# A change to a kernel

A Trainium2 kernel in raw Bass. Each change is traced through the code before it is run; then its result is given, and at the end why.

## The inputs

From the reference program:

~~~python
D_MODEL = 1024
BATCH = 1
SEQ = 512
DEPTH = 2
HEAD_DIM = 64
SSD_WIDTH = D_MODEL // 2
SSD_HEADS = SSD_WIDTH // HEAD_DIM
SSD_GROUPS = 2
SSD_STATE = 128
SSD_CONV = 4
SSD_CHUNK = 128
SSD_CONV_DIM = SSD_WIDTH + 2 * SSD_GROUPS * SSD_STATE
SB_WIDTH = D_MODEL // 4
SB_HEADS = SB_WIDTH // HEAD_DIM
SB_BLOCK = 128
NSA_WIDTH = D_MODEL // 4
NSA_HEADS = NSA_WIDTH // HEAD_DIM
CMP_LEN = 32
CMP_STRIDE = 16
SEL_BLOCK = 64
SEL_TOPK = 16
WINDOW = 512
NSA_QBLOCK = 128
FORCE_SCORE = 1e9
MIX_WIDTH = SSD_WIDTH + SB_WIDTH + NSA_WIDTH
ROT_DIM = HEAD_DIM // 4
ROPE_THETA = 500000.0
PEER_HEADS = 8
N_KEYS = 128
N_EXPERTS = N_KEYS * N_KEYS
PEER_TOPK = 16
PEER_QDIM = 256
PEER_TOKEN_BLOCK = 128
NORM_EPS = 1e-6
IN_SIZES = (SSD_WIDTH, SSD_CONV_DIM, SSD_HEADS, 3 * SB_WIDTH, NSA_WIDTH, 6 * HEAD_DIM, 3 * NSA_HEADS)
IN_DIM = sum(IN_SIZES)
IN_SPLITS = tuple(sum(IN_SIZES[:i + 1]) for i in range(len(IN_SIZES) - 1))
kernel_name = "hybrid_ssd_stickbreak_nsa_peer"
def setup_inputs(seed: int = 0) -> dict:
    key = jax.random.key(seed)
    ks = jax.random.split(key, 24)
    L, D = DEPTH, D_MODEL
    nrm = lambda k, shape, scale: jax.random.normal(k, shape, jnp.float32) * scale
    dt0 = jnp.exp(jax.random.uniform(ks[5], (L, SSD_HEADS), jnp.float32, math.log(1e-3), math.log(1e-1)))
    return {
        "x": nrm(ks[0], (BATCH, SEQ, D), 1.0),
        "norm1_w": 1.0 + nrm(ks[1], (L, D), 0.02),
        "w_in": nrm(ks[2], (L, D, IN_DIM), D ** -0.5),
        "conv_w": nrm(ks[3], (L, SSD_CONV, SSD_CONV_DIM), SSD_CONV ** -0.5),
        "conv_b": nrm(ks[4], (L, SSD_CONV_DIM), 0.02),
        "dt_bias": dt0 + jnp.log(-jnp.expm1(-dt0)),
        "a_log": jnp.log(jax.random.uniform(ks[6], (L, SSD_HEADS), jnp.float32, 1.0, 16.0)),
        "d_skip": 1.0 + nrm(ks[7], (L, SSD_HEADS), 0.02),
        "ssd_norm_w": 1.0 + nrm(ks[8], (L, SSD_WIDTH), 0.02),
        "sb_out_w": 1.0 + nrm(ks[9], (L, SB_WIDTH), 0.02),
        "nsa_q_norm_w": 1.0 + nrm(ks[10], (L, HEAD_DIM), 0.02),
        "nsa_k_norm_w": 1.0 + nrm(ks[11], (L, 3, HEAD_DIM), 0.02),
        "nsa_cmp_pos": nrm(ks[12], (L, 2, CMP_LEN, HEAD_DIM), 0.1),
        "nsa_cmp_w": nrm(ks[13], (L, 2, CMP_LEN * HEAD_DIM, HEAD_DIM), (CMP_LEN * HEAD_DIM) ** -0.5),
        "nsa_out_w": 1.0 + nrm(ks[14], (L, NSA_WIDTH), 0.02),
        "w_out": nrm(ks[15], (L, MIX_WIDTH, D), MIX_WIDTH ** -0.5),
        "norm2_w": 1.0 + nrm(ks[16], (L, D), 0.02),
        "peer_w_q": nrm(ks[17], (L, D, PEER_HEADS * PEER_QDIM), D ** -0.5),
        "peer_sub_keys": nrm(ks[18], (L, 2, N_KEYS, PEER_QDIM // 2), (PEER_QDIM // 2) ** -0.5),
        "peer_u": nrm(ks[19], (L, N_EXPERTS, D), D ** -0.5),
        "peer_v": nrm(ks[20], (L, N_EXPERTS, D), (PEER_HEADS * PEER_TOPK) ** -0.5),
    }
def setup_inputs(seed=0):
    import zlib
    import numpy as np
    out = dict(_drawn_inputs(seed))
    spreads = {}
    factors = {'conv_b': 2.833,
     'd_skip': 6.479,
     'ssd_norm_w': 3.981,
     'sb_out_w': 5.266,
     'nsa_q_norm_w': 5.759,
     'nsa_k_norm_w': 6.968,
     'nsa_out_w': 5.031,
     'norm2_w': 8.0}
    for name, (base, spread) in spreads.items():
        noise = np.random.default_rng([zlib.crc32(name.encode()), seed]).standard_normal(out[name].shape)
        drawn = base * np.exp(spread * noise) if base else spread * noise
        out[name] = __import__('jax').numpy.asarray(drawn.astype(out[name].dtype))
    for name, factor in factors.items():
        out[name] = (out[name] * factor).astype(out[name].dtype)
    return out
~~~

## The kernel

This version passes the check below. Parts that the changes do not touch are left out, as marked.

~~~python
from contextlib import ExitStack
import numpy as np
import concourse.bass as bass
from concourse import mybir
DEPTH, SEQ, D, P = 2, 512, 1024, 128
BLOCKS = SEQ // P
KT = D // P
HD = 64
SSD_W, SSD_H, SSD_N, TAPS = 512, 8, 128, 4
SB_H, NSA_H = 4, 4
CMP_LEN, CMP_STRIDE, CMP_PAD = 32, 16, 32
PEER_H, TOPK, KEYS = 8, 16, 128
EXPERTS = KEYS * KEYS
SLOTS = PEER_H * TOPK
EPS = 1e-6
NEG = -1e30
SCALE = HD ** -0.5
Z0, XS0, BM0, CM0, DT0, SBQ0, SBK0, SBV0, NQ0, KV0, GATE0 = 0, 512, 1024, 1280, 1536, 1544, 1800, 2056, 2312, 2568, 2952
KC, VC, KS, VS, KW, VW = (KV0 + HD * i for i in range(6))
VBW = 256 + 2 * HD + 12 + 8
# ... lines 21 to 25 left out
PAIR = 2 * P
# ... lines 27 to 38 left out
VECTOR_SUMS = [0, *(int(n) for n in np.cumsum(BY_VECTOR))]
CONST, PARAM = {}, {}
def packed(pieces, table):
    at, parts = 0, []
    for name, piece in pieces.items():
        piece = np.asarray(piece, np.float32)
        table[name] = (at, at + piece.shape[-1])
        at += piece.shape[-1]
        parts.append(piece)
    return np.ascontiguousarray(np.concatenate(parts, -1))
def constants():
    i = np.arange(P)
    row, col = i[:, None], i[None, :]
    last = np.arange(CMP_PAD) * CMP_STRIDE + CMP_LEN - 1
    token = np.arange(SEQ).reshape(BLOCKS, P).T
    visible = np.broadcast_to(last[None, None, None, :] <= token[:, :, None, None], (P, BLOCKS, NSA_H, CMP_PAD)).reshape(P, -1)
    inv = np.float32(500000.0) ** (-np.arange(0, 16, 2, dtype=np.float32) / np.float32(16))
    angle = (np.arange(SEQ, dtype=np.float32)[:, None] * inv[None, :]).astype(np.float32)
    rope = np.concatenate([np.cos(angle), np.sin(angle)], 1).reshape(BLOCKS, P, 16)
    return packed({
# ... lines 59 to 61 left out
        "ones": np.ones((P, 1)),
        "neg_ones": -np.ones((P, 1)),
        "later": np.where(row > col, NEG, 0.0),
        "stay": row < col,
        "stay_neg": np.where(row < col, 0.0, NEG),
        "causal_neg": np.where(col <= row, 0.0, NEG),
# ... lines 68 to 74 stand in the diff
def by_dim(v):
    return v.reshape(KT, P).T
def parameters(a):
    out = []
    for l in range(DEPTH):
        wide = lambda v: np.broadcast_to(v.reshape(1, -1), (P, v.size))
        k = a["nsa_k_norm_w"][l]
        out.append(packed({
            "conv_w": a["conv_w"][l].reshape(TAPS, KT, P).transpose(2, 1, 0).reshape(P, -1),
            "conv_b": by_dim(a["conv_b"][l]),
            "pos": np.concatenate([a["nsa_cmp_pos"][l, 1].T, a["nsa_cmp_pos"][l, 0].T], 0),
            "keys": a["peer_sub_keys"][l].transpose(2, 0, 1).reshape(P, -1),
            "n1w": by_dim(a["norm1_w"][l]),
            "catw": by_dim(np.concatenate([a["ssd_norm_w"][l], a["sb_out_w"][l], a["nsa_out_w"][l]])),
            "n2w": by_dim(a["norm2_w"][l]),
            "dtb": wide(a["dt_bias"][l]), "alog": wide(a["a_log"][l]), "dskip": wide(a["d_skip"][l]),
            "qkw": wide(np.concatenate([k[0], k[1], k[2]] + [a["nsa_q_norm_w"][l]] * NSA_H)),
            "n2w_wide": wide(a["norm2_w"][l]),
        }, PARAM))
    return np.stack(out)
def weight_slots(a):
    out = np.zeros((DEPTH, W_SLOTS, P, KT, 256), np.float32)
    for l in range(DEPTH):
# ... lines 98 to 104 left out
        out[l, S_VB + 1, :, :, 0:VBW - 256] = np.concatenate([cut(VS, HD), cut(VW, HD), cut(GATE0, 12), cut(DT0, 8)], 2)
        out[l, S_NA] = np.concatenate([cut(VC, HD), cut(KC, HD), cut(KS, HD), cut(KW, HD)], 2)
        out[l, S_NA + 1] = cut(NQ0, 256)
        cw = a["nsa_cmp_w"][l].reshape(2, CMP_LEN, HD, HD).transpose(0, 2, 1, 3).reshape(2, HD, -1)
        out[l, S_CMP] = np.concatenate([cw[1], cw[0]], 0).reshape(P, KT, 256)
# ... lines 110 to 118 left out
def phases():
    head = [("n1a", 0, .3), ("n1b", 0, 0), ("n1c", 0, .3), ("n1t0", 1.8, 0), ("n1t1", 1.8, 0), ("n1e0", 0, 1.3), ("n1e1", 0, 1.3)]
    for j in range(18):
        head.append((f"u{j}", 3.45, 0))
        if 2 <= j < 10:
            head.append((f"cv{j - 2}", 0, 1.5))
        if 3 <= j < 11:
# ... lines 126 to 132 stand in the diff
    cmp_ = [("cz", 0, 1.2)] + [(f"cm{i}", 1.7, 0) for i in range(4)]
# ... lines 134 to 145 stand in the diff
            tail += [(f"r{k}b", 0, 2.2), (f"r{k}c", 0, 2.6)]
    tail += [("g0", 0, .4), ("g1", 0, 0), ("g2", 0, 1.2)]
    return head + middle + cmp_ + att + tail
PHASES = phases()
ORDER = {name: i for i, (name, *_) in enumerate(PHASES)}
assert len(ORDER) == len(PHASES)
def slots():
    work = np.array([max(cost) + .5 for _, *cost in PHASES])
    at, out = ORDER["r0"], []
    for part, lo, hi in ((work[:at], TRUNK_AT, ROUTE_AT), (work[at:], ROUTE_AT, DONE_AT)):
# ... lines 156 to 164 stand in the diff
    ALU, ACT, AX = mybir.AluOpType, mybir.ActivationFunctionType, mybir.AxisListType
    V, S, T, G = nc.vector, nc.scalar, nc.tensor, nc.gpsimd
    ctx = ExitStack()
    with ctx:
        def sb(name, shape, dt=fp32):
            return ctx.enter_context(nc.sbuf_tensor(name, shape, dt))
        consts = sb("consts", [P, max(hi for _, hi in CONST.values())])
        few = PARAM["n2w_wide"][0]
        params, n2w_wide = sb("params", [P, few]), sb("n2w_wide", [P, D])
        def const(name):
            lo, hi = CONST[name]
            return consts[:, lo:hi]
# ... lines 177 to 179 left out
        ident, iota16 = const("ident"), const("iota")
        X = sb("X", [P, BLOCKS, D])
# ... lines 182 to 184 left out
        h2 = sb("h2", [P, D])
        u_rows, v_rows = sb("u_rows", [P, U_RING, D]), sb("v_rows", [P, V_RING, D])
# ... lines 187 to 193 left out
        state, tail = sb("state", [P, SSD_W]), sb("tail", [P, KT, TAPS - 1])
        sm = {n: sb("sm_" + n, [P, c]) for n, c in dict(
            ss1=2, rs1=2, ss5=2, rs5=2, ss2=2, rs2=2, ss3=2, rs3=2, ss4=2, rs4=2, ssq=12, rsq=12, ssc=1, rsc=1,
            dtp=16, dta=16, dt=16, ea=8, dtA=16, acs=48, nacs=16, ed=48, sg=24, mx=16, nm=16, sums=16, coef=16,
# ... lines 198 to 201 left out
        sizes = dict(xin=KT * (PAIR + TAPS - 1), xbc=2048, zs=1024, sbqT=512, nA=1024, gd=40, nqT=512, xs_tm=1024, b_tm=512, decay=1024,
                     mix=2048, stick=896 * 3, tmp_y=512)
        arena = sb("arena", [P, sum(sizes.values())])
# ... lines 205 to 214 left out
        x_dt, x_dec = pairs(part("xin", 1024)), pairs(part("xin", 1024, 1024))
        xbc = part("xbc", 2048).rearrange("p (i t) -> p i t", i=KT)
        zs = pairs(part("zs", 1024))
# ... lines 218 to 223 left out
        decay = part("decay", 1024)
# ... lines 225 to 227 left out
        mix = pairs(part("mix", 2048))
# ... lines 229 to 233 left out
        tmp_o, junk_o = part("stick", 512, 2048), part("tmp_y", 512)
        cmp_z = part("xbc", 1024).rearrange("p (j c) -> p j c", j=CMP_LEN)
        rep, v_bd = part("xbc", 256, 1024), part("xbc", 256, 1280)
        kn, kbd, k2, kn2 = (part("xbc", n, 1536 + o) for n, o in ((HD, 0), (HD, 64), (128, 128), (HD, 256)))
# ... lines 238 to 255 left out
        def sig(name):
            if name not in sems:
                sems[name] = ctx.enter_context(nc.semaphore(name))
            return sems[name]
# ... lines 260 to 269 left out
        def full(ins, name):
            return ins.then_inc(sig(f"bank{placed[name][0]}_full"), 1)
# ... lines 272 to 275 left out
        def freed(ins, name):
            return ins.then_inc(sig(f"bank{placed[name][0]}_free"), 1)
# ... lines 278 to 281 left out
        def made(ins, name):
            given[name] = given.get(name, 0) + 1
            return ins.then_inc(sig(name), 1)
        def nth(n, name, k):
            return n * PER[name] + k
        class InOrder:
            def __init__(self, eng, name):
                self.eng, self.sem, self.n = eng, sig(name), 0
            def put(self, ins):
                self.n += 1
                ins.then_inc(self.sem, 1)
# ... lines 293 to 312 left out
        quarter = [slice(b * 256, (b + 1) * 256) for b in range(4)]
# ... lines 314 to 324 left out
        def tensor_tracks(pe, n):
# ... lines 326 to 356 left out
            def head():
                for b in range(2):
                    yield f"n1t{b}"
                    if n == 0 and b == 0:
                        pe.wait_ge(sig("consts_in"), 16)
                        pe.wait_ge(sig("x_in0"), 16)
                    turned("h", b, X[:, 2 * p + b], lambda k: ("diag1", 0), "n1e")
                for j, (what, *at_u) in enumerate(UNITS):
                    yield f"u{j}"
                    if j == 0:
                        for b in range(2):
                            for half in range(2):
                                wait_freed(pe, f"{n}.h{b}{half}")
                    if what == "f":
                        features("f", at_u[0], UNIT_SLOT[j], f"u{j + 1}")
                    elif what == "sv":
                        tokens(f"sv{at_u[0]}", at_u[0], UNIT_SLOT[j], f"u{j + 1}")
                    elif what == "kv":
                        tokens(f"kv{at_u[0]}", at_u[0], UNIT_SLOT[j], f"u{j + 1}", VBW - 256)
                    else:
                        tokens(f"{what}{at_u[0]}{at_u[1]}", at_u[0], UNIT_SLOT[j], f"u{j + 1}")
            def ssd():
                yield "dt3"
                pe.wait_ge(sig("dtA"), nth(n, "dtA", 1))
# ... lines 381 to 383 left out
                for b in range(2):
                    yield f"xt{b}"
                    if b == 0:
                        pe.wait_ge(sig("xbc"), nth(n, "xbc", 8))
# ... lines 388 to 395 left out
                for b in range(2):
# ... lines 397 to 420 left out
                    pe.wait_ge(sig("x_dt"), nth(n, "x_dt", b + 1))
# ... lines 422 to 425 left out
                    if 2 * p + b < BLOCKS - 1:
                        out = take(pe, f"{n}.st{b}", f"ys{b}")
                        wait_freed(pe, f"{n}.bt{b}")
                        pe.wait_ge(sig("x_dec"), nth(n, "x_dec", b + 1))
# ... lines 430 to 447 left out
            def stick_r():
                last_kb = 2 * p + 1
                wide = lambda kb: P if kb == last_kb else PAIR
                for h in range(SB_H):
                    yield f"sr{h}"
                    pe.wait_ge(sig("softplus"), nth(n, "softplus", h + 1))
# ... lines 454 to 483 left out
            def keys():
                for b in range(2):
                    yield f"nt{b}"
                    if b == 0:
                        pe.wait_ge(sig("roped"), nth(n, "roped", 1))
                    out = take(pe, f"{n}.nt{b}", f"ne{b}")
                    T.transpose(out[:, blk[0]], nA[:, b, 256:384], ident)
                    T.transpose(out[:, blk[1]], nA[:, b, 384:512], ident)
                    for i in range(2):
                        last = T.transpose(out[:, blk[2 + i]], twice[:, b, i], ident)
                    full(last, f"{n}.nt{b}")
                out = take(pe, f"{n}.kc", "ne1")
                for b in range(2):
                    last = T.transpose(out[:, blk[b]], nA[:, b, 0:128], ident)
                full(last, f"{n}.kc")
            def compressed():
                weights = w_ring[:, (n * W_SLOTS + S_CMP) % W_RING].rearrange("p (j e) -> p j e", j=CMP_LEN)
                for i in range(4):
                    yield f"cm{i}"
                    if i == 0:
                        wait_slot(S_CMP)
                        pe.wait_ge(sig("cmp_z"), nth(n, "cmp_z", 1))
# ... lines 506 to 522 left out
                pe.wait_ge(sig("k2"), nth(n, "k2", 1))
# ... lines 524 to 537 left out
                pe.wait_ge(sig("cmp_p"), nth(n, "cmp_p", 1))
# ... lines 539 to 547 left out
            def attention():
                for k in range(ATT + 5):
                    yield f"t{k}"
                    if k < ATT:
                        b, i = divmod(k, 2 * NSA_H)
                        br, h = divmod(i, NSA_H)
                        base, width = 64 * (h % 2), (2 * p + b + 1) * P
# ... lines 555 to 578 left out
            def out_():
                for b in range(2):
                    yield f"mt{b}"
                    turned("mt", b, mix[:, b], lambda k: ("diag2", 2) if k < 4 else ("diag3", 4) if k < 6 else ("diag4", 6), "me")
# ... lines 583 to 589 left out
                for b in range(2):
                    yield f"n2t{b}"
                    turned("n", b, X[:, 2 * p + b], lambda k: ("diag5", 0), "n2e")
                for k in range(2 * PEER_H + 2):
# ... lines 594 to 600 left out
                    if k >= 2:
# ... lines 602 to 604 left out
                        for b in range(2):
                            last = T.matmul(out[:, blk[b]], qT[m % 2][:, blk[b]], param("keys")[:, m % 2 * P:(m % 2 + 1) * P],
                                            start=True, stop=True)
                        full(last, f"{n}.sc{m}")
            return [head(), ssd(), stick_z(), stick_r(), stick_o(), keys(), compressed(), attention(), out_()]
        def tensor_program(pe):
            run = Phases(tensor_tracks(pe, 0))
            run.upto(len(PHASES) - 1)
            for s in range(GATHERS + LAG):
# ... lines 614 to 618 left out
                if t >= 0 and not BY_VECTOR[t]:
# ... lines 620 to 624 left out
                    for half in range(2):
                        at_h = slice(half * 512, (half + 1) * 512)
# ... lines 627 to 630 left out
                    run.upto(phase_after(n, s))
        def scalar_tracks(act, n, chain):
            l, p = divmod(n, PAIRS)
            here = slice(p * PAIR, (p + 1) * PAIR)
            def copy(dst, src, **k):
# ... lines 636 to 641 stand in the diff
                yield "n1a"
                if n == 0:
                    act.wait_ge(sig("consts_in"), 16)
                    act.wait_ge(sig("x_in0"), 16)
                elif l:
                    act.wait_ge(sig("x_done"), 2 * (n - 1))
# ... lines 648 to 656 stand in the diff
                    yield f"u{j + 1}"
                    if what == "f":
                        m = at_u[0]
                        name = f"{n}.f{m}"
                        bank = wait_full(act, name)
                        if m < 8:
                            freed(copy(xin[:, m, TAPS - 1:], bank[:, 0:PAIR]), name)
                        elif m < 10:
                            freed(copy(sbqT[:, m - 8], bank[:, 0:PAIR], scale=SCALE), name)
                        else:
                            freed(copy(sbkT[:, m - 10, here], bank[:, 0:PAIR]), name)
                    elif what == "z":
# ... lines 669 to 671 left out
                        freed(S.activation(zs[:, b, quarter[i]], bank[:, 0:256], ACT.Silu), name)
# ... lines 673 to 682 left out
                    else:
# ... lines 684 to 686 left out
                        freed(copy(nA[:, b, quarter[i]], bank[:, 0:256]), name)
            def conv():
                for i in range(KT):
                    yield f"cs{i}"
                    if i == 0 and n == 0:
                        act.wait_ge(sig("params_in"), 16)
                    act.wait_ge(sig("conv"), nth(n, "conv", i + 1))
                    made(S.activation(xbc[:, i], xbc[:, i], ACT.Silu, bias=param("conv_b")[:, i:i + 1]), "xbc")
            def ssd():
                yield "dt1"
                act.wait_ge(sig("dtp"), nth(n, "dtp", 1))
                chain(S.activation(sm["dta"][:], sm["dtp"][:], ACT.Abs))
                chain(S.activation(sm["dta"][:], sm["dta"][:], ACT.Exp, scale=-1.0))
                S.activation(sm["sg"][:].rearrange("p (b g) -> p b g", b=2), gd[:, :, 0:12], ACT.Exp, scale=-1.0)
                S.activation(sm["ea"][:], param("alog"), ACT.Exp)
                made(S.activation(sm["dta"][:], sm["dta"][:], ACT.Ln, bias=1.0), "dt_log")
                yield "dt5"
                act.wait_ge(sig("acs"), nth(n, "acs", 1))
                made(S.activation(sm["ed"][:], sm["acs"][:], ACT.Exp), "ed")
                for b in range(2):
                    yield f"xe{b}"
                    if b == 0:
                        act.wait_ge(sig("sqq"), nth(n, "sqq", 1))
# ... lines 710 to 713 left out
                for b in range(2):
                    for g_ in range(2):
# ... lines 716 to 719 left out
                        for h in range(4):
                            at_h = 4 * g_ + h
                            last = S.activation(decay[:, at_h * P:(at_h + 1) * P], bank[:, h * P:(h + 1) * P], ACT.Exp,
                                                bias=sm["nacs"][:, 8 * b + at_h:8 * b + at_h + 1])
                        freed(last, f"{n}.l{b}{g_}")
# ... lines 725 to 731 stand in the diff
                    if h >= 2:
                        wait_full(act, f"{n}.sr{h - 2}{p}")
                    at_g = []
                    for i, group in enumerate(groups(p)):
                        width = group[1][1] + group[1][2]
                        bank = wait_full(act, f"{n}.sz{h}{i}")
                        dst = plus[h % 2][:, 512 * i:512 * i + width]
                        at_g.append((dst, chain.put(S.activation(dst, bank[:, 0:width], ACT.Abs))))
                    for i, (dst, k) in enumerate(at_g):
                        chain.upto(k)
                        at_g[i] = dst, chain.put(S.activation(dst, dst, ACT.Exp, scale=-1.0))
                    for dst, k in at_g:
                        chain.upto(k)
                        last = S.activation(dst, dst, ACT.Ln, bias=1.0)
                    made(last, "sb_ln")
            def stick_e():
                for h in range(SB_H):
                    yield f"se{h}"
                    if h:
                        wait_full(act, f"{n}.so{h - 1}")
                    for i, group in enumerate(groups(p)):
                        width = group[1][1] + group[1][2]
                        bank = wait_full(act, f"{n}.sr{h}{i}")
                        freed(S.activation(wT[:, 512 * i:512 * i + width], bank[:, 0:width], ACT.Exp), f"{n}.sr{h}{i}")
            def stick_w():
                for h in range(SB_H):
                    yield f"sw{h}"
                    bank = wait_full(act, f"{n}.so{h}")
                    at_h = SSD_W + h * HD
                    ins = copy(mix[:, :, at_h:at_h + HD], bank[:, 0:2 * HD].rearrange("p (b d) -> p b d", b=2))
                    freed(ins, f"{n}.so{h}")
                yield "y3"
# ... lines 764 to 777 stand in the diff
                    bank = wait_full(act, f"{n}.nt{b}")
                    copy(nqT[:, :, blk[b]], bank[:, 0:256].rearrange("p (a t) -> p a t", a=2), scale=SCALE)
                    freed(copy(nkT[:, :, blk[2 * p + b]], bank[:, 256:512].rearrange("p (a t) -> p a t", a=2)), f"{n}.nt{b}")
                if n == 0:
                    act.wait_ge(sig("cache_zero"), 1)
                bank = wait_full(act, f"{n}.kc")
                freed(copy(kcvcT[:, here], bank[:, 0:PAIR]), f"{n}.kc")
            def compressed():
                yield "ke"
                bank = wait_full(act, f"{n}.kt")
                freed(copy(kbd, bank[:, 0:64]), f"{n}.kt")
                yield "ca"
                wait_freed(act, f"{n}.cs")
                made(S.activation(csc, csc, ACT.Exp), "cmp_e")
                yield "ce"
                bank = wait_full(act, f"{n}.cpt")
                freed(copy(cpT, bank[:, 0:256]), f"{n}.cpt")
            def attention():
                for k in range(2, ATT + 5):
                    yield f"t{k}"
                    if k - 2 < ATT:
                        j = k - 2
                        width = (2 * p + j // (2 * NSA_H) + 1) * P
                        act.wait_ge(sig("row_max"), nth(n, "row_max", j + 1))
                        if j == 0:
                            wait_full(act, f"{n}.so{SB_H - 1}")
                        if j >= 2:
                            wait_full(act, f"{n}.p{j - 2}")
                        freed(S.activation(probs[j % 2][:, 0:width], wait_full(act, f"{n}.s{j}")[:, 0:width], ACT.Exp,
                                           bias=sm["nm"][:, j:j + 1], accum_out=sm["sums"][:, j:j + 1]), f"{n}.s{j}")
                    if 0 <= k - 4 < ATT:
                        j = k - 4
                        width = (2 * p + j // (2 * NSA_H) + 1) * P
                        bank = wait_full(act, f"{n}.p{j}")
                        if j >= 2:
                            act.wait_ge(sig("att_o"), nth(n, "att_o", j - 1))
                        freed(copy(probsT[j % 2][:, 0:width], bank[:, 0:width]), f"{n}.p{j}")
            def attended():
# ... lines 816 to 824 stand in the diff
                for b in range(2):
# ... lines 826 to 833 stand in the diff
                for k in range(1, 2 * PEER_H + 3):
                    yield f"r{k}"
                    if k - 1 < 2 * PEER_H:
                        m = k - 1
                        bank = wait_full(act, f"{n}.q{m}")
                        if m >= 2:
                            wait_full(act, f"{n}.sc{m - 2}")
                        freed(copy(qT[m % 2], bank[:, 0:PAIR]), f"{n}.q{m}")
                    if k >= 3:
                        m = k - 3
                        bank = wait_full(act, f"{n}.sc{m}")
                        if m >= 2:
                            act.wait_ge(sig("top"), nth(n, "top", m - 1))
                        freed(copy(sc_s[m % 2].rearrange("p b k -> p (b k)"), bank[:, 0:256]), f"{n}.sc{m}")
# ... lines 848 to 854 stand in the diff
            run.upto(len(PHASES) - 1)
            for s in range(GATHERS + LAG):
                n = s // PER_STEP + 1
                if s % PER_STEP == 0 and n < STEPS:
                    run = Phases(scalar_tracks(act, n, chain))
                if s % TOPK == 0 and 0 < s <= GATHERS:
# ... lines 861 to 864 left out
                    made(S.activation(gel[:, b % 2, at_s:at_s + TOPK], dots[:, b % 2, at_s:at_s + TOPK], ACT.Gelu), "gelu")
                t = s - LAG + DIAG_LEAD
                if 0 <= t < GATHERS and not BY_VECTOR[t]:
# ... lines 868 to 872 left out
                    made(S.activation(diag[:, i % DIAG_RING], ident, ACT.Copy, scale=wgt[:, b % 2, at_t:at_t + 1]), "diag")
                if n < STEPS:
                    run.upto(phase_after(n, s))
        def vector_tracks(dve, n, chain):
            l, p = divmod(n, PAIRS)
            def tt(out, in0, in1, op=ALU.mult):
# ... lines 879 to 884 left out
            def head():
                for b in range(2):
                    yield f"n1e{b}"
                    if b == 0:
                        dve.wait_ge(sig("params_in"), 16 * (l + 1))
                    evacuate("h", b, "n1w")
            def conv():
                for i in range(KT):
                    yield f"cv{i}"
                    tap = lambda t: param("conv_w")[:, i * TAPS + t:i * TAPS + t + 1]
                    wait_freed(dve, f"{n}.f{i}")
                    if i == 0:
                        dve.wait_ge(sig("carry"), nth(n, "carry", 1))
                    chain(V.tensor_scalar(xbc[:, i], xin[:, i, 0:PAIR], tap(0), None, ALU.mult))
                    for t in range(1, TAPS):
                        ins = V.scalar_tensor_tensor(xbc[:, i], xin[:, i, t:t + PAIR], tap(t), xbc[:, i], ALU.mult, ALU.add)
                        if t < TAPS - 1:
                            chain(ins)
                        else:
                            made(ins, "conv")
            heads = lambda t: t.rearrange("p (h d) -> p h d", d=HD)
            g4 = sm["sg"][:].rearrange("p (b h c) -> p c b h", b=2, c=3)
            def ssd():
# ... lines 908 to 913 left out
                dve.wait_ge(sig("dt_log"), nth(n, "dt_log", 1))
                chain(V.scalar_tensor_tensor(sm["dt"][:], sm["dtp"][:], 0.0, sm["dta"][:], ALU.max, ALU.add))
                made(V.scalar_tensor_tensor(by_b("dtA"), by_b("dt"), -1.0, sm["ea"][:].unsqueeze(1).to_broadcast([P, 2, SSD_H]),
                                            ALU.mult, ALU.mult), "dtA")
# ... lines 918 to 921 left out
                freed(V.tensor_copy(sm["acs"][:, 0:32], bank[:, 0:32]), f"{n}.cum")
# ... lines 923 to 926 left out
                for b in range(2):
                    yield f"dm{b}"
                    for g_ in range(2):
# ... lines 930 to 932 left out
                        ins = tt(m, m, bank[:, blk[g_]].unsqueeze(1).to_broadcast([P, 4, P]))
# ... lines 934 to 936 left out
                    dve.wait_ge(sig("xskip"), nth(n, "xskip", b + 1))
                    if p or b:
                        bank = wait_full(dve, f"{n}.yo{b}")
                        dve.wait_ge(sig("ed"), nth(n, "ed", 1))
                        chain(tt(y, y, wait_full(dve, f"{n}.yd{b}")[:], ALU.add))
# ... lines 942 to 944 left out
                    else:
                        freed(tt(y, wait_full(dve, f"{n}.yd{b}")[:], y, ALU.add), f"{n}.yd{b}")
# ... lines 947 to 951 left out
                    if 2 * p + b < BLOCKS - 1:
                        bank = wait_full(dve, f"{n}.st{b}")
                        if p or b:
                            chain(tt(s3, s3, over(sm["ed"][:, 16 + 8 * b:24 + 8 * b], HD)))
                            ins = freed(tt(state[:], bank[:], state[:], ALU.add), f"{n}.st{b}")
                        else:
                            ins = freed(V.tensor_copy(state[:], bank[:]), f"{n}.st{b}")
                        wait_freed(dve, f"{n}.st{b}")
            def stick():
                for h in range(SB_H):
                    yield f"sp{h}"
                    dve.wait_ge(sig("sb_ln"), nth(n, "sb_ln", h + 1))
                    for i, group in enumerate(groups(p)):
                        width = group[1][1] + group[1][2]
# ... lines 966 to 969 left out
                    for b in range(2):
                        at_p = col_of(2 * p + b)
                        ins = tt(plus[h % 2][:, at_p:at_p + P], plus[h % 2][:, at_p:at_p + P], const("stay"))
                    made(ins, "softplus")
            def keys():
# ... lines 975 to 984 left out
                dve.wait_ge(sig("rsq"), nth(n, "rsq", 1))
# ... lines 986 to 998 left out
                for i in range(2):
                    ins = V.tensor_copy(twice[:, :, i].rearrange("p b (a d) -> p b a d", a=2),
                                        seven[:, :, 1 + i].unsqueeze(2).to_broadcast([P, 2, 2, HD]))
                made(ins, "roped")
            def compressed():
# ... lines 1004 to 1009 left out
                for half in range(2):
                    js = slice(CMP_STRIDE * half, CMP_STRIDE * (half + 1))
                    ins = tt(cmp_z[:, js], spread[:, :, half:half + CMP_PAD],
# ... lines 1013 to 1026 left out
                dve.wait_ge(sig("rsc"), nth(n, "rsc", 1))
                chain(V.tensor_scalar(kn, kn, sm["rsc"][:], None, ALU.mult))
# ... lines 1029 to 1038 left out
                dve.wait_ge(sig("cmp_e"), nth(n, "cmp_e", 1))
# ... lines 1040 to 1045 left out
                dve.wait_ge(sig("sgate"), nth(n, "sgate", 1))
                bank = wait_full(dve, f"{n}.oc")
                for b in range(2):
                    ins = tt(heads(nsa_o[:, b]), heads(bank[:, quarter[b]]), over(g4[:, 0, b], HD))
                freed(ins, f"{n}.oc")
            def attention():
                for k in range(1, ATT + 1):
                    yield f"t{k}"
                    j = k - 1
                    width = (2 * p + j // (2 * NSA_H) + 1) * P
                    bank = wait_full(dve, f"{n}.s{j}")
                    chain(V.reduce_max(sm["mx"][:, j:j + 1], bank[:, 0:width], AX.X))
                    made(V.tensor_scalar(sm["nm"][:, j:j + 1], sm["mx"][:, j:j + 1], -1.0, None, ALU.mult), "row_max")
            def attended():
                for b in range(2):
                    yield f"nc{b}"
                    at_b = slice(8 * b, 8 * b + 8)
                    wait_freed(dve, f"{n}.s{8 * b + 7}")
                    chain(V.reciprocal(sm["coef"][:, at_b], sm["sums"][:, at_b]))
                    cf = sm["coef"][:, at_b].rearrange("p (c h) -> p c h", c=2)
                    chain(tt(cf, cf, g4[:, 1:3, b]))
                    dve.wait_ge(sig("att_o"), nth(n, "att_o", 8 * (b + 1)))
                    name = f"{n}.at{b}"
                    wait_freed(dve, f"{n}.oc")
                    freed(tt(heads(tmp_o), heads(banks[BANKS - 1][:]), over(sm["coef"][:, at_b], HD)), name)
                    wait_freed(dve, name)
                    chain(tt(tmp_o[:, 0:256], tmp_o[:, 0:256], nsa_o[:, b], ALU.add))
                    made(tt(mix[:, b, SSD_W + 256:], tmp_o[:, 0:256], tmp_o[:, 256:512], ALU.add), "nsa_y")
            def out_():
                for b in range(2):
                    yield f"me{b}"
                    evacuate("mt", b, "catw")
                for j in range(8):
                    yield f"o{j + 1}"
                    q, b = divmod(j, 2)
                    bank = wait_full(dve, f"{n}.o{q}{b}")
                    xq = X[:, 2 * p + b, quarter[q]]
                    freed(tt(xq, bank[:, 0:256], xq, ALU.add), f"{n}.o{q}{b}")
                for b in range(2):
                    yield f"n2e{b}"
                    evacuate("n", b, "n2w")
# ... lines 1087 to 1134 left out
            def route():
                for k in range(4, 23):
# ... lines 1137 to 1155 left out
                    if m < 2 * PEER_H:
                        h, half = divmod(m, 2)
                        made(V.tensor_copy(sif[:, h % 2, half], si[:, h % 2, half]), "top")
                        dve.wait_ge(sig("top"), nth(n, "top", m + 1))
# ... lines 1160 to 1176 left out
            return [head(), conv(), ssd(), stick(), keys(), compressed(), attention(), attended(), out_(), route()]
        vector_picks = [0] * 3
        def vector_program(dve):
# ... lines 1180 to 1182 left out
            for s in range(GATHERS + LAG):
# ... lines 1184 to 1186 left out
                if s < GATHERS:
                    b, at_s = divmod(s, SLOTS)
                    if at_s == 0:
                        m = n - 1
                        dve.wait_ge(sig("rs5"), nth(m, "rs5", 1))
# ... lines 1192 to 1195 left out
                        made(V.scalar_tensor_tensor(h2[:], X[:, b % BLOCKS], sm["rs5"][:, b % 2:b % 2 + 1], n2w_wide[:],
                                                    ALU.mult, ALU.mult), "h2")
# ... lines 1198 to 1202 left out
                    made(V.tensor_tensor_reduce(out=rows_u, in0=rows_u, in1=h2[:], scale=1.0, scalar=0.0, op0=ALU.mult,
                                                op1=ALU.add, accum_out=dots[:, b % 2, at_s:at_s + 1]), "u_used")
                if s % TOPK == 1 and TOPK < s < GATHERS + TOPK:
                    head = s // TOPK - 1
                    b, at_s = divmod(head * TOPK, SLOTS)
                    dve.wait_ge(sig("gelu"), head + 1)
                    at_g = b % 2 * SLOTS + at_s
                    made(V.tensor_tensor(wgt[:, b % 2, at_s:at_s + TOPK], gel[:, b % 2, at_s:at_s + TOPK],
                                         g[:, b // 2 % 2, at_g:at_g + TOPK], ALU.mult), "weights")
                t = s - LAG
                b, at_t = divmod(t, SLOTS)
                Xb = X[:, b % BLOCKS]
                if t >= 0 and BY_VECTOR[t]:
# ... lines 1216 to 1219 left out
                    made(V.scalar_tensor_tensor(Xb, v_rows[:, t % V_RING, :], wgt[:, b % 2, at_t:at_t + 1], Xb, ALU.mult, ALU.add),
                         "v_used_vector")
                if t >= 0 and at_t == SLOTS - 1:
                    dve.wait_ge(sig("v_used"), before(t + 1)[0])
                    dve.wait_ge(sig("v_used_vector"), before(t + 1)[1])
                    made(V.tensor_tensor(Xb, acc[:], Xb, ALU.add), "x_done")
                if n < STEPS:
                    run.upto(phase_after(n, s))
# ... lines 1228 to 1244 stand in the diff
                    made(G.memset(xin[:, :, 0:TAPS - 1], 0.0), "carry")
                if p == 0:
                    yield "xt0"
                    wait_freed(pool, f"{n}.f7")
                    chain(G.tensor_copy(tail[:], xin[:, :, PAIR:PAIR + TAPS - 1]))
                for b in range(2):
                    yield f"xp{b}"
                    if b == 0:
                        pool.wait_ge(sig("conv"), nth(n, "conv", 8))
                        pool.wait_ge(sig("params_in"), 16 * (l + 1))
                        pool.wait_ge(sig("ed"), nth(n, "ed", 1))
                    wait_freed(pool, f"{n}.xt{b}")
                    made(G.tensor_tensor(heads(x_dt[:, b]), heads(xs_tm[:, b]), over(sm["dt"][:, 8 * b:8 * b + 8], HD), ALU.mult), "x_dt")
# ... lines 1258 to 1284 stand in the diff
            run.upto(len(PHASES) - 1)
            for s in range(GATHERS + LAG):
                n = s // PER_STEP + 1
                if s % PER_STEP == 0 and n < STEPS:
# ... lines 1289 to 1314 left out
        def sync_program(sy):
            xb = x_dram.rearrange("o (b p) d -> (o p) b d", p=P)
            sy.dma_start(X[:, 0:2], xb[:, 0:2]).then_inc(sig("x_in0"), 16)
            sy.dma_start(consts[:], const_dram).then_inc(sig("consts_in"), 16)
            for n in range(STEPS):
                for i in range(W_SLOTS):
# ... lines 1321 to 1333 left out
                    if n == 0 and i == 8:
                        sy.dma_start(n2w_wide[:], param_dram[0, :, few:]).then_inc(sig("n2w_in"), 16)
                        sy.dma_start(X[:, 2:4], xb[:, 2:4]).then_inc(sig("x_in1"), 16)
            ob = out_dram.rearrange("o (b p) d -> (o p) b d", p=P)
            for b in range(BLOCKS):
                sy.wait_ge(sig("x_done"), BLOCKS * (DEPTH - 1) + b + 1)
                sy.dma_start(ob[:, b:b + 1], X[:, b:b + 1]).then_inc(sig(f"out{b}"), 16)
# ... lines 1341 to 1372 left out
~~~

## The check

Each version is built for the chip and then run in the instruction-level simulator with its race detector on. The run must end, and the outputs must be finite and agree with the reference within bounds. A version can fail by a data race, a semaphore race, a deadlock, NaN or inf, wrong values, a read of memory that it has not written, or a refusal by the build. The simulator fills memory that was never written with NaN and refuses most reads of bytes that still belong to an earlier tile. The race detector takes semaphore waits and drains, with what follows from them, as order. Queue order serves between TensorE's matmuls and transposes, except in the row-tile case below; on another engine it does not order a compute instruction's write after an earlier compute instruction's read, whatever the distance. It also counts as data races, when nothing orders them, two engines on one PSUM bank and 32-partition quadrant, reads included; two matmuls from different row tiles of one tiling mode into one bank and quadrant; and two Pool instructions in which different Q7 cores both read or both write the same 16 partitions, the cores being counted from each operand's start partition. A wait on an engine's compute instruction covers its earlier compute instructions. Most reads of SBUF or PSUM bytes last written under another tensor's name are refused, padding included.

## Change 1, to the kernel above

~~~diff
--- before.py
+++ after.py
@@ -68,7 +68,7 @@
         "iota": np.broadcast_to(i[:TOPK], (P, TOPK)),
         "cmp_neg": np.where(visible, 0.0, NEG),
         "cmp_any": token >= CMP_LEN - 1,
-        "neg_half": np.full((P, 1), -0.5),
+        "eps": np.full((P, 1), EPS),
         "head_of": (row // CMP_PAD) == np.arange(NSA_H)[None, :],
         "rope": rope.transpose(1, 0, 2).reshape(P, -1),
     }, CONST)
@@ -126,7 +126,7 @@
             head.append((f"cs{j - 3}", 0, 0))
     order = ("u18 sz0 u19 sl0 u20 sp0 u21 sz1 dt0 dt1 u22 sl1 u23 sr0 u24 se0 dt2 sp1 dt3 xt0 np0 dt4 so0 dt5 xe0 sr1 sw0 se1 xt1 sz2 xe1 sl2 so1 "
              "xp0 np1 sp2 sw1 dl00 xp1 de00 np2 sr2 dl01 se2 cb0 de01 np3 sz3 dm0 sl3 so2 np4 sp3 sw2 nt0 yp0 ne0 ya0 ys0 sr3 dl10 se3 nt1 "
-             "de10 ne1 dl11 so3 cb1 de11 sw3 dm1 yp1 ya1 ys1 y3 y2 y4 y5")
+             "de10 ne1 dl11 so3 cb1 de11 sw3 dm1 yp1 ya1 ys1 y3 y2 y5")
     cost = dict(u=(3, 0), sz=(1.2, 0), sr=(4, 0), so=(1.2, 0), sp=(0, 1.6), dt=(0, .6), xt=(.8, 0), np=(0, 1.8), dl=(1.8, 0), cb=(.5, 0),
                 dm=(0, 1.3), nt=(.6, 0), yp=(3.5, 0), ya=(0, 1.2), ys=(0, 1.3))
     middle = [(x, *cost.get(x[0] if x[0] == "u" else x[:2], (0, 0))) for x in order.split()]
@@ -134,12 +134,12 @@
     cmp_ += [("cr", 0, .5), ("ct", .3, 0), ("k0", 0, 1), ("k1", 0, 0), ("k2", 0, .8), ("kt", .2, 0), ("ke", 0, 0), ("cs", 1, 0), ("cx0", 0, .9),
              ("ca", 0, 0), ("cx1", 0, 1.2), ("cp", .3, 0), ("ce", 0, 0), ("oc", .9, 0), ("og", 0, .7)]
     att = [(f"t{k}", 2.5 if k < 8 else 3.5, .7) for k in range(ATT + 5)]
-    att[13:13] = [("nc0", 0, 2), ("nd0", 0, 0), ("nr0", 0, 0), ("ng0", 0, 0)]
-    att += [("nc1", 0, 2), ("nd1", 0, 0), ("nr1", 0, 0), ("ng1", 0, 0)]
+    att[13:13] = [("nc0", 0, 2), ("nd0", 0, 0), ("ng0", 0, 0)]
+    att += [("nc1", 0, 2), ("nd1", 0, 0), ("ng1", 0, 0)]
     tail = [("mt0", 1.8, 0), ("mt1", 1.8, 0), ("me0", 0, 1.3), ("me1", 0, 1.3)]
     for j in range(9):
         tail += [(f"o{j}", 3.45 * (j < 8), .4 * (j > 0))]
-    tail += [("n2a", 0, 0), ("n2b", 0, 0), ("n2c", 0, 0), ("n2t0", 1.8, 0), ("n2t1", 1.8, 0), ("n2e0", 0, 1.3), ("n2e1", 0, 1.3)]
+    tail += [("n2a", 0, 0), ("n2c", 0, 0), ("n2t0", 1.8, 0), ("n2t1", 1.8, 0), ("n2e0", 0, 1.3), ("n2e1", 0, 1.3)]
     for k in range(23):
         tail.append((f"r{k}", 3.9 if k < 16 else .3, 1.9 if k >= 4 else 0))
         if k >= 4:
@@ -156,9 +156,9 @@
         out += list(lo + (np.cumsum(part) - part) / part.sum() * (hi - lo))
     return np.array(out)
 SLOT_OF = slots()
-PER = dict(sq1=1, rs1=1, diag1=2, carry=1, conv=8, xbc=8, dtp=1, dt_log=1, dtA=1, acs=1, ed=1, sb_ln=4, softplus=4, x_dt=2, x_dec=2,
-           xskip=2, y=2, sq2=1, sq3=1, rs2=1, rs3=1, diag2=2, diag3=2, sqq=1, rsq=1, sqc=1, rsc=1, roped=1, sgate=1, cmp_z=1, k2=1,
-           cmp_e=1, cmp_p=1, row_max=16, att_o=16, nsa_y=2, sq4=2, rs4=2, diag4=2, sq5=1, rs5=1, diag5=2, top=16,
+PER = dict(diag1=2, carry=1, conv=8, xbc=8, dtp=1, dt_log=1, dtA=1, acs=1, ed=1, sb_ln=4, softplus=4, x_dt=2, x_dec=2,
+           xskip=2, y=2, diag2=2, diag3=2, sqq=1, rsq=1, sqc=1, rsc=1, roped=1, sgate=1, cmp_z=1, k2=1,
+           cmp_e=1, cmp_p=1, row_max=16, att_o=16, nsa_y=2, diag4=2, rs5=1, diag5=2, top=16,
            g_sub=1, g_exp=1, gate=1, idx=1, h2=2)
 def trunk(nc, x_dram, const_dram, param_dram, w_dram, u_dram, v_dram, out_dram):
     fp32, u32 = mybir.dt.float32, mybir.dt.uint32
@@ -636,6 +636,10 @@
                 return S.activation(dst, src, ACT.Copy, **k)
             def squares(dst, src, name, b):
                 return S.activation(dst, src, ACT.Square, accum_out=sm["ss" + name][:, b:b + 1])
+            def rstd(name, width, at_c=slice(None)):
+                out = sm["rs" + name][:, at_c]
+                chain(S.activation(out, sm["ss" + name][:, at_c], ACT.Ln, scale=1.0 / width, bias=const("eps")))
+                return S.activation(out, out, ACT.Exp, scale=-0.5)
             def diagonal(name, b, at_d):
                 made(copy(dg[:, at_d + b], ident, scale=sm["rs" + name][:, b:b + 1]), "diag" + name)
             def head():
@@ -648,9 +652,9 @@
                 else:
                     act.wait_ge(sig("x_in1"), 16)
                 squares(mix[:, 0], X[:, 2 * p], "1", 0)
-                made(squares(mix[:, 1], X[:, 2 * p + 1], "1", 1), "sq1")
+                chain(squares(mix[:, 1], X[:, 2 * p + 1], "1", 1))
+                chain(rstd("1", D))
                 yield "n1c"
-                act.wait_ge(sig("rs1"), nth(n, "rs1", 1))
                 for b in range(2):
                     diagonal("1", b, 0)
                 for j, (what, *at_u) in enumerate(UNITS):
@@ -725,7 +729,7 @@
                 yield "y2"
                 act.wait_ge(sig("y"), nth(n, "y", 2))
                 squares(zs[:, 0], mix[:, 0, 0:SSD_W], "2", 0)
-                made(squares(zs[:, 1], mix[:, 1, 0:SSD_W], "2", 1), "sq2")
+                chain(squares(zs[:, 1], mix[:, 1, 0:SSD_W], "2", 1))
             def stick_l():
                 for h in range(SB_H):
                     yield f"sl{h}"
@@ -764,14 +768,22 @@
                 wait_full(act, f"{n}.yd1")
                 wait_freed(act, f"{n}.so{SB_H - 1}")
                 squares(decay[:, quarter[0]], mix[:, 0, SSD_W:SSD_W + 256], "3", 0)
-                made(squares(decay[:, quarter[1]], mix[:, 1, SSD_W:SSD_W + 256], "3", 1), "sq3")
+                chain(squares(decay[:, quarter[1]], mix[:, 1, SSD_W:SSD_W + 256], "3", 1))
                 yield "y5"
-                act.wait_ge(sig("rs2"), nth(n, "rs2", 1))
-                act.wait_ge(sig("rs3"), nth(n, "rs3", 1))
+                act.wait_ge(sig("x_dec"), nth(n, "x_dec", 2))
+                chain(rstd("2", SSD_W))
+                chain(rstd("3", 256))
                 for b in range(2):
                     diagonal("2", b, 2)
                 for b in range(2):
                     diagonal("3", b, 4)
+            def norms():
+                yield "np1"
+                act.wait_ge(sig("sqq"), nth(n, "sqq", 1))
+                made(rstd("q", HD), "rsq")
+                yield "k1"
+                act.wait_ge(sig("sqc"), nth(n, "sqc", 1))
+                made(rstd("c", HD), "rsc")
             def keys():
                 for b in range(2):
                     yield f"ne{b}"
@@ -816,9 +828,9 @@
                 for b in range(2):
                     yield f"nd{b}"
                     act.wait_ge(sig("nsa_y"), nth(n, "nsa_y", b + 1))
-                    made(squares(junk_o[:, quarter[b]], mix[:, b, SSD_W + 256:], "4", b), "sq4")
+                    chain(squares(junk_o[:, quarter[b]], mix[:, b, SSD_W + 256:], "4", b))
                     yield f"ng{b}"
-                    act.wait_ge(sig("rs4"), nth(n, "rs4", b + 1))
+                    chain(rstd("4", 256, slice(b, b + 1)))
                     diagonal("4", b, 6)
             def out_():
                 yield "n2a"
@@ -826,8 +838,9 @@
                     for q in range(4):
                         wait_freed(act, f"{n}.o{q}{b}")
                     ins = squares(mix[:, b], X[:, 2 * p + b], "5", b)
-                made(ins, "sq5")
+                chain(ins)
                 yield "n2c"
+                made(rstd("5", D), "rs5")
                 act.wait_ge(sig("rs5"), nth(n, "rs5", 1))
                 for b in range(2):
                     diagonal("5", b, 0)
@@ -848,7 +861,7 @@
                 yield "g1"
                 act.wait_ge(sig("g_sub"), nth(n, "g_sub", 1))
                 made(S.activation(g[:, n % 2], g[:, n % 2], ACT.Exp), "g_exp")
-            return [head(), conv(), ssd(), stick_l(), stick_e(), stick_w(), keys(), compressed(), attention(), attended(), out_()]
+            return [head(), conv(), ssd(), stick_l(), stick_e(), stick_w(), norms(), keys(), compressed(), attention(), attended(), out_()]
         def scalar_program(act):
             chain = InOrder(act, "scalar_chain")
             run = Phases(scalar_tracks(act, 0, chain))
@@ -1228,17 +1241,11 @@
         def pool_tracks(pool, n, chain):
             l, p = divmod(n, PAIRS)
             heads = lambda t: t.rearrange("p (h d) -> p h d", d=HD)
-            def rstd(name, width, at_c=slice(None)):
-                out = sm["rs" + name][:, at_c]
-                chain(G.tensor_scalar(out, sm["ss" + name][:, at_c], 1.0 / width, EPS, ALU.mult, ALU.add))
-                made(G.tensor_tensor(out, out, const("neg_half").to_broadcast([P, out.shape[1]]), ALU.pow), "rs" + name)
             def all_():
                 yield "n1b"
                 if n == 0:
                     pool.wait_ge(sig("consts_in"), 16)
                     made(G.memset(kcvcT[:], 0.0), "cache_zero")
-                pool.wait_ge(sig("sq1"), nth(n, "sq1", 1))
-                rstd("1", D)
                 if p:
                     made(G.tensor_copy(xin[:, :, 0:TAPS - 1], tail[:]), "carry")
                 else:
@@ -1258,27 +1265,7 @@
                     made(G.tensor_tensor(heads(mix[:, b, 0:SSD_W]), heads(xs_tm[:, b]), over(param("dskip"), HD), ALU.mult), "xskip")
                     pool.wait_ge(sig("x_dt"), nth(n, "x_dt", b + 1))
                     made(G.tensor_tensor(heads(x_dec[:, b]), heads(x_dt[:, b]), over(sm["ed"][:, 32 + 8 * b:40 + 8 * b], HD), ALU.mult), "x_dec")
-            def norms():
-                yield "np1"
-                pool.wait_ge(sig("sqq"), nth(n, "sqq", 1))
-                rstd("q", HD)
-                yield "y4"
-                pool.wait_ge(sig("sq2"), nth(n, "sq2", 1))
-                rstd("2", SSD_W)
-                pool.wait_ge(sig("sq3"), nth(n, "sq3", 1))
-                rstd("3", 256)
-                yield "k1"
-                pool.wait_ge(sig("sqc"), nth(n, "sqc", 1))
-                rstd("c", HD)
-            def attended():
-                for b in range(2):
-                    yield f"nr{b}"
-                    pool.wait_ge(sig("sq4"), nth(n, "sq4", b + 1))
-                    rstd("4", 256, slice(b, b + 1))
-                yield "n2b"
-                pool.wait_ge(sig("sq5"), nth(n, "sq5", 1))
-                rstd("5", D)
-            return [all_(), norms(), attended()]
+            return [all_()]
         def pool_program(pool):
             chain = InOrder(pool, "pool_chain")
             run = Phases(pool_tracks(pool, 0, chain))
~~~

### Trace

**Step 1. Inventory.**
- Constants: `neg_half` [P,1] becomes `eps` [P,1], the same width.
- Phase lists: `y4`, `nr0`, `nr1` and `n2b` go.
- `PER`: `sq1`..`sq5` and `rs1`..`rs4` go; `rs5`, `rsq` and `rsc` stay.
- Scalar `rstd`: Ln with `scale=1.0 / width, bias=const("eps")` into `rs*`, then Exp with scale -0.5 in place.
- Scalar `n1a`, `y2`, `y3`, `nd`, `n2a`: `made(..., "sqK")` becomes `chain(...)`.
- Scalar `n1c`, `y5`, `ng`: the waits on `rs1`..`rs4` go; `y5` gains a wait on `x_dec`.
- Scalar gains a track `norms()` (`np1`, `k1`).
- Scalar `n2c` makes `rs5`.
- Pool loses `rstd`, `norms()`, `attended()` and the `sq1` wait in front of `carry`.

**Step 2. Legality and value.** Ln computes ln(ss/width + eps), and Exp of -0.5 times that is (ss/width + eps)^-0.5, the old formula. The Trainium skill's ScalarE page gives `func(scale * in + bias)` with a [128,1] pointer bias allowed. `const("eps")` is fp32 [P,1] in SBUF. For an all-zero compressed row, ln(1e-6) = -13.8 and exp(6.9) = 1000, which is finite. The page's 400-ulp generation budget for exp is small in fp32. The operands are legal and the values agree.

**Step 3. Who writes `eps` before the first read?** `consts` comes from the sync DMA with `consts_in`. Scalar `n1a` at n=0 has `act.wait_ge(sig("consts_in"), 16)` before the squares and the Ln. No printed use of `neg_half` remains.

**Step 4. Read-after-write on Scalar.** In `n1a`, `squares(..., 0)` is unwaited and `chain(squares(..., 1))` follows. `InOrder.put` increments. The call form is left out, but existing code uses `chain(Abs)`, then `chain(Exp)` on the same `dta`, so it waits. A wait on the second square covers the first, so both columns of `ss1` are ready. Ln is chained before Exp reads it, and `chain(rstd("1", D))` waits Exp before `diagonal` reads `rs1`. Statistics 2 and 3 are chained in `y2` and `y3`, both before `y5` in the order string. In `ng`, Ln reads column b after `nd{b}` chained that square. In `n2a` `ins` is the b=1 square, chained. In `n2c`, Exp is `made` as `rs5` and waited before the diagonals.

**Step 5. Write-after-read on the statistics.** Does the next step's Ln overwrite `rs1` while old `diag1` copies read it? Many Scalar chain waits lie between, and each covers earlier Scalar work. `ss*` is now read by Scalar only in these cases, under chain. `rsq` is read by Vector after its `rsq` wait. The next Ln waits for `sqq` of the new step, which the old Pool write also relied on. `rsc` is alike with `sqc`. `rs5` is read by Vector's `h2`: the new Ln follows `wait_freed(act, f"{n}.o{q}{b}")`, Vector increments issued in the same step. Pool's old write had exactly this order, reached through `sq5`; the first writer only changes engine, so the read stays protected.

**Step 6. Phase order and deadlock.** The new track yields `np1` then `k1`, increasing in `ORDER`. The order string has `np0 dt4 so0 dt5 xe0` before `np1`, and Scalar already waits `sqq` at `xe0`, so the wait at `np1` is met. `k0` precedes `k1`. At `y5`, `x_dec` 2 comes from Pool `xp1`, which needs `ed` (`dt5`) and `xt1` freed by Scalar at `xe1`; both precede `xp1`. For n=0 the target is 2, for n=1 it is 4, for n=3 it is 8; Pool makes two per step. Nothing waits on a later phase. Every removed phase name has its yields removed in the printed code.

**Step 7. Orders that the old `rs` waits carried from Pool to Scalar.** At n=1 Scalar writes `xin[:, m, TAPS-1:]`, while Pool at n=0 copied `tail` from `xin`, then read and wrote `x_dt` and `x_dec`, which are `part("xin", 1024)` and the next 1024 floats. The old `rs1` wait covered those. Now `act.wait_ge(sig("x_dec"), nth(n, "x_dec", 2))` at `y5` covers Pool's last trunk instruction of the step, with `tail`, `x_dt` and `xskip` in front of it. It also covers Pool's reads of `ed` and `xs_tm` before Scalar rewrites them. For step 1, b=1, where Tensor skips `st`, this wait is the one that catches `x_dec`. `cache_zero` keeps its own wait in `keys`.

Vector's old `rsq` wait also covered `xp0`. Its `y` update still waits `xskip`, which covers `x_dt`. The old `rsc` wait covered `xp1`; Scalar's `rsc` now comes after `y5`, so it carries that too.

**Step 8. Orders that the old `sq` waits carried to Pool.** Pool's `xskip` writes `mix`, where Scalar's `n1a` squares put junk. Does anything follow `sq1`? `pool.wait_ge(sig("ed"), nth(n, "ed", 1))` stands in `xp0`, and `ed` is a later Scalar instruction, so it covers the squares.

**Step 9. `carry` without `sq1`.** `xin` has row length 259, so columns 0..2 of row m are floats 259m..259m+2. Rows 0 to 3 fall in `x_dt` and rows 4 to 7 in `x_dec`. Tensor reads both in step n-1, and Pool's own `x_dec` reads `x_dt`. At n=0 there is no earlier user. At n=1 Pool enters the gather loop at s=0. The gather of expert rows needs step 0's `idx`, produced in the routing tail. Vector reaches that after waiting on Scalar copies and `sc` banks, whose Tensor matmuls are issued after all `yd` and `st` matmuls; and Scalar's `y5` has waited `x_dec`. So an `idx` wait before the tracks advance orders `carry` after every old reader. The same holds at s=256 for n=2 and s=512 for n=3. The Pool lines 1289 to 1314 that would hold this wait are left out; a gather without it would read unfinished indices in the passing kernel too. The position of that wait before `run.upto` is not printed. This is the least closed place.

Within step n, Scalar's writes start at column 3, disjoint from `carry`, and Vector's `conv` waits `carry`. The reader side is intact.

**Step 10. Semaphores.** `rs5`, `rsq` and `rsc` each have one producer engine, now Scalar, once per step, matching `PER`. Vector's targets are unchanged. No printed line waits for a removed `sq` or `rs` name. Sync's weight and parameter waits are left out.

**Step 11. Weighing.** No certain failure appears. The riskiest new access is Pool's `carry` write to `xin` at n≥1, ordered by the `idx` dependence of the gathers; Scalar's reuse of `xin` is closed by the new `x_dec` wait at `y5`. Should the forecast miss, a data race on `xin` at `carry` is the likeliest form. The expected result is a pass.

Verdict before the run: it passes the check (chance of passing: 80 in 100).

### Result

The version passed the check. It also gave the right result on a Trainium2 chip.

## Why change 1 passed

A near version failed with a data race:

~~~text
RaceCondition: Single-core race (core 0)
WRITE(arena) without proper synchronization with prior op READ(arena) which is Pool instruction #165, but this WRITE is only synchronized with Pool instructions through #164.
Prior Instruction I-20197 :  PL TensorTensor wait:S[x_dt]>=4 out=[dt.float32@arena_set+1536:[[15040, 128], [1, 512]]] in=[dt.float32@arena_set+512:[[15040, 128], [1, 512]], dt.float32@sm_ed_set+40:[[48, 128], [1, 8], [0, 64]]] op=AluOpType.mult  update:S[x_dec]++1
[cut]
~~~

From that version to this one:

~~~diff
--- before.py
+++ after.py
@@ -771,4 +771,5 @@
                 chain(squares(decay[:, quarter[1]], mix[:, 1, SSD_W:SSD_W + 256], "3", 1))
                 yield "y5"
+                act.wait_ge(sig("x_dec"), nth(n, "x_dec", 2))
                 chain(rstd("2", SSD_W))
                 chain(rstd("3", 256))
~~~

At step 1, block 3, `2 * p + b < BLOCKS - 1` is false, so Tensor never waits for `x_dec` there. The old kernel caught that instruction when Scalar waited on `rs2` and `rs3`, which Pool produced afterwards. With those waits gone, only `act.wait_ge(sig("x_dec"), nth(n, "x_dec", 2))` at `y5` covers it.

The near version lacks exactly that line. Its message names Pool #165, which waits `S[x_dt]>=4` (n=1, b=1), reads `arena_set+512` (`x_dt[:, 1]`) and writes `+1536` (`x_dec[:, 1]`). The later write is known to be ordered only through #164, likely `xskip`, for which Vector waits. The writer is not named. Likely it is Scalar's `copy(sc_s[m % 2]...)` at `r3` of the same step, whose bytes overlap `x_dt[:, 1]`; step 2's reuse of `xin`, by Pool's `carry` memset, whose row 2 starts at float 518, or by Scalar's `copy(xin[:, m, TAPS - 1:], ...)`, comes later.

For Pool's memset too the check's rule decides: on Pool, queue order does not order a write after an earlier read. A wait or an explicit drain is needed, even for Pool's own memset. In this version Scalar carries the `x_dec` completion directly to its own copies, and likely through routing and `idx` back to Pool; the lines of that last link are left out.

The chip run shows a correct result for this version. The near version on a chip: not run.

The trace in hindsight. Step 7 decided it: it saw that Tensor skips `st` for block 3 of step 1, so the `y5` wait alone catches `x_dec`, and that this wait replaces cover once given by Pool's `rs` semaphores. The near run confirms that spot. Step 9 rests on left-out lines: the position of the `idx` wait before `carry`, in the Pool gather loop. Step 5's `rs5` reuse and step 4's `chain` call form also rest on unprinted lines. The pass settles these doubts for the simulator's check: no race on `xin` at `carry`, and none on `rs5`.

To carry over. When work moves off an engine and its semaphores go, list what each removed wait also covered on that engine. Check the last trip, where a consumer skips its usual wait, before its buffer is reused.
